# A change to a kernel

A Trainium2 kernel in raw Bass. Each change is traced through the code before it is run; then its result is given, and at the end why.

## The inputs

From the reference program:

~~~python
D_MODEL = 1024
BATCH = 1
SEQ = 1024
DEPTH = 2
N_MIXERS = 3
NORM_EPS = 1e-6
ROPE_THETA = 10000.0
RET_HEADS = 4
RET_QK_DIM = D_MODEL // RET_HEADS
RET_V_DIM = 2 * D_MODEL // RET_HEADS
RET_CHUNK = 128
LRU_WIDTH = -(-(4 * D_MODEL // 3) // 256) * 256
LRU_BLOCKS = 8
LRU_BLOCK_W = LRU_WIDTH // LRU_BLOCKS
LRU_C = 8.0
CONV_WIDTH = 4
SWA_HEAD_DIM = 64
SWA_Q_HEADS = D_MODEL // SWA_HEAD_DIM
SWA_KV_HEADS = 4
SWA_GROUP = SWA_Q_HEADS // SWA_KV_HEADS
SWA_WINDOW = 128
SWA_BLOCK = 128
FFN_HIDDEN = -(-(8 * D_MODEL // 3) // 256) * 256
N_RET = len(range(0, DEPTH, N_MIXERS))
N_LRU = len(range(1, DEPTH, N_MIXERS))
N_SWA = len(range(2, DEPTH, N_MIXERS))
kernel_name = 'hybrid_retention_rglru_swa_sink_decoder'
~~~

The reference program's inputs, by name, type and shape:

~~~text
x: float32 [1, 1024, 1024]
positions: int32 [1, 1024]
mix_norm: float32 [2, 1024]
ffn_norm: float32 [2, 1024]
final_norm: float32 [1024]
ret_w_in: float32 [1, 1024, 6144]
ret_w_out: float32 [1, 2048, 1024]
lru_w_in: float32 [1, 1024, 3072]
lru_conv_w: float32 [1, 4, 1536]
lru_conv_b: float32 [1, 1536]
lru_w_r: float32 [1, 8, 192, 192]
lru_b_r: float32 [1, 8, 192]
lru_w_i: float32 [1, 8, 192, 192]
lru_b_i: float32 [1, 8, 192]
lru_lambda: float32 [1, 1536]
lru_w_out: float32 [1, 1536, 1024]
swa_w_qkv: float32 [0, 1024, 1536]
swa_b_qkv: float32 [0, 1536]
swa_sinks: float32 [0, 16]
swa_w_out: float32 [0, 1024, 1024]
swa_b_out: float32 [0, 1024]
ffn_w_gu: float32 [2, 1024, 5632]
ffn_w_down: float32 [2, 2816, 1024]
~~~

## The kernel

This version passes the check below. Parts that the changes do not touch are left out, as marked.

~~~python
from collections import namedtuple
from contextlib import ExitStack
import concourse.bass as bass
from concourse import mybir
from concourse.alu_op_type import AluOpType as ALU
ACT = mybir.ActivationFunctionType
AX_X = mybir.AxisListType.X
F32 = mybir.dt.float32
F32R = mybir.dt.float32r
I32 = mybir.dt.int32
P = 128
D = 1024
# ... lines 13 to 15 left out
BANK = 512
EPS = 1e-6
HEADS = 4
DK = D // HEADS
DV = 2 * D // HEADS
# ... lines 21 to 30 left out
ITEMS = HEADS * N_CHUNKS
# ... lines 32 to 47 left out
PRODUCTS = 7
F_UNITS, F_MM, F_EV, F_SUMS = 2 * PRODUCTS + 4, 2 * PRODUCTS + 18, 10 + 16, 8
TILES = 4
G_UP = TILES * PRODUCTS
# ... lines 52 to 66 left out
IN_UNITS = 24
OUT_UNITS = 64
PROJECTED = 7 * IN_UNITS
RETENTION = Counts(PROJECTED, PROJECTED, 5 * IN_UNITS, 4 * IN_UNITS, IN_UNITS, 0, 0, 0, 0, 0, IN_UNITS // 2,
                   IN_UNITS // 2)
OUT = RETENTION.after(Counts(OUT_UNITS, OUT_UNITS, 0, 0, 0, 0, 0, 0, 0, 0, OUT_UNITS // 8, OUT_UNITS // 8))
NOTHING = Counts(*[0] * 12)
def counts(pairs, fours):
    return Counts(*(o + p * pairs + f * fours for o, p, f in zip(OUT, OF_PAIR, OF_FOUR)))
RET = -1
FIRST = {RET: NOTHING, 0: counts(0, 0), 1: counts(1, GROUPS_OF_4[0])}
IN_ORDER = ([(kind, h, i) for h, kinds in ((0, "v"), (1, "v"), (0, "qk"), (1, "qk"), (2, "vqk"), (3, "vqk"))
             for kind in kinds for i in ((0, 1) if kind == "v" else (0,))]
            + [("g", h, i) for h in range(HEADS) for i in range(2)])
def in_no(kind, h, i=0):
    return IN_ORDER.index((kind, h, i))
def turned_no(r):
    return sum(IN_ORDER[i][0] in "qk" for i in range(r))
def plain_no(r):
    return r - turned_no(r)
def gate_no(r):
    return r - HEADS * 4
def in_ev(r, e):
    return (EV_FIRST.index((r, e)) if r < 2 else 5 * r + e) + 1
ITEM_PARTS = 4
FIRST_PART = 47
PARTS = {}
for m in range(ITEM_PARTS * ITEMS):
    PARTS.setdefault(FIRST_PART + m * 16 // 9, []).append((m // ITEM_PARTS, m % ITEM_PARTS))
# ... lines 96 to 103 stand in the diff
END_1 = counts(4, sum(GROUPS_OF_4))
def four(layer, g):
    return counts(1 + layer, layer * GROUPS_OF_4[0] + g)
def x_done(nh, s):
    return 5 * TILES + 4 * ((D_A12, D_S4), (D_A22, D_S3))[s // 4][nh] + s % 4 + 1
E_T5, E_T7, E_T6, E_C21, E_C12 = range(5)
UNIT_EV = tuple(range(14)) + (14, 22, 23, 31)
PLACES = [(u, p) for u in range(TILES) for p in range(PRODUCTS)]
PLACES_FIRST = [(u, p) for p in (0, 4, 1, 2, 3) for u in range(2)] + [(u, p) for u in range(2) for p in (5, 6)]
AT = {up: i for i, up in enumerate(PLACES)}
AT_FIRST = {up: i for i, up in enumerate(PLACES_FIRST)}
EV_FIRST = [(0, E_T5), (1, E_T5), (0, E_T7), (0, E_T6), (0, E_C21), (1, E_T7), (1, E_T6), (0, E_C12), (1, E_C21),
            (1, E_C12)]
SUMS_FIRST = [(0, 1), (0, 2), (0, 3), (1, 1), (1, 2), (1, 3), (0, 6), (1, 6)]
FOUR = range(4)
HN_ACT = ([(w, k) for k in FOUR for w in ("Q11h", "q11")] + [(w, k) for k in FOUR for w in ("Q21h", "q21")]
          + [("T1h", 0), ("q12", 0), ("q12", 1), ("T1h", 1), ("T1h", 2), ("q12", 2), ("T1h", 3), ("q12", 3)]
          + [("T3h", k) for k in FOUR] + [("Q22h", k) for k in (0, 1, 3, 2)] + [("T2h", k) for k in FOUR]
          + [("T4h", k) for k in FOUR])
HN_DVE = ([("Q11l", k) for k in FOUR] + [("Q21l", k) for k in FOUR]
          + [("T1", k) for k in FOUR] + [("T1l", 0), ("T1l", 1), ("T3", 0), ("T1l", 2), ("T1l", 3)]
          + [("T3", k) for k in (1, 2, 3)] + [("T2", k) for k in (0, 1, 3, 2)] + [("Q22l", 0)] + [("T3l", k) for k in FOUR]
          + [("Q22l", 1), ("Q22l", 3)] + [("T2l", k) for k in FOUR] + [("Q22l", 2)]
# ... lines 127 to 139 left out
class Tally:
# ... lines 141 to 144 left out
    def end(self, turns):
# ... lines 146 to 154 left out
def build(nc, x, positions, mix_norm, ffn_norm, final_norm, ret_w_in, ret_w_out, lru_w_in, lru_conv_w,
# ... lines 156 to 158 left out
    with ctx:
# ... lines 160 to 226 left out
        o_dram = nc.dram_tensor("attended", (4 * HEADS, P, S), F32, kind="Internal").ap()
# ... lines 228 to 242 left out
        def row_form(h, k, i):
            c = slice(k * 512 + i * P, k * 512 + (i + 1) * P)
            return rows_hi[h][:, c], rows_lo[h][:, c]
        def out_ring(w):
            return wo[w % RING][0][:], wo[w % RING][1][:]
        def bank(e, a=0, n=BANK):
            return ps[:, (e % 8) * BANK + a:(e % 8) * BANK + a + n]
# ... lines 250 to 351 left out
        f_mm, f_ev, f_t, f_sig = sem("f_mm"), sem("f_ev"), sem("f_t"), sem("f_sig")
# ... lines 353 to 368 left out
        def _(sp):
            def x_blocks(first, end):
                for s in range(first, end):
# ... lines 372 to 386 left out
            def in_rows(r):
                kind, h, i = IN_ORDER[r]
                a = {"q": h * DK, "k": D + h * DK, "v": 2 * D + h * DV + i * 2 * P,
                     "g": 2 * D + HEADS * DV + h * DV + i * 2 * P}[kind]
# ... lines 391 to 439 left out
                spilled(r + 1)
                if it:
                    sp.wait_ge(r_ot, 2 * it)
                sp.dma_start(v_raw[:].rearrange("p (d n) -> p d n", d=4),
                             tokens(in_dram[2 * r:2 * r + 4], 4, c * ITEM, ITEM)).then_inc(r_vin, 16)
            def store_o(it):
                h, c = divmod(it, N_CHUNKS)
                sp.wait_ge(r_oc, 2 * it + 2)
                sp.dma_start(tokens(o_dram[4 * h:4 * h + 4], 4, c * ITEM, ITEM),
                             o_raw[:].rearrange("p (d n) -> p d n", d=4)).then_inc(r_ost, 16)
            def load_rows(q):
                half, h = divmod(q, HEADS)
                if q >= 3:
                    sp.wait_ge(r_rl, q - 1 if q > 4 else q - 2)
                else:
                    sp.wait_ge(r_ot, 2 * ITEMS)
                    sp.wait_ge(r_rope, 12 * 2 * HEADS)
                    sp.wait_ge(r_o, 2 * ITEMS)
                sp.wait_ge(r_ost, 16 * N_CHUNKS * (h + 1))
                r = in_no("g", h)
                spilled(r)
                spilled(r + 1)
                for src, dst in zip((o_dram[4 * h:4 * h + 4], in_dram[2 * r:2 * r + 4]), o_and_g(q)):
# ... lines 463 to 469 stand in the diff
                    sp.wait_ge(f_wready, PROJECTED + w - 8 + 1)
                f_load(w % 8, ret_w_out[0][k * P:(k + 1) * P, nh * 512:(nh + 1) * 512])
            def x_again(half):
                for s in range(4 * half, 4 * half + 4):
                    sp.dma_start(X[:, s * D:(s + 1) * D], x[0, s * P:(s + 1) * P, :]).then_inc(x_back[half], 16)
            def retention():
                x_blocks(0, 4)
                rows_0, rows_1 = in_rows(0), in_rows(1)
                for i in (0, 3):
                    f_load(i, rows_0[i])
                    f_load(4 + i, rows_1[i])
                x_blocks(4, SB)
                for i in (1, 2):
                    f_load(i, rows_0[i])
                for i in (1, 2):
                    f_load(4 + i, rows_1[i])
                sp.dma_start(pos[:], positions.to_broadcast([P, S])).then_inc(pos_in, 16)
                sp.dma_start(invf[:], inv_freq).then_inc(pos_in, 16)
                sp.dma_start(mask[:], causal[:, 0:SCORE_N]).then_inc(mask_in, 16)
                sp.dma_start(gam[:].rearrange("p (h n) -> p h n", h=HEADS), decay.rearrange("h p n -> p h n"))\
                  .then_inc(decay_in, 16)
                in_weights(2, 12)
                in_weights(3, 14)
                spill(0)
                spill(1)
                for r in range(2, IN_UNITS):
                    for p in range(PRODUCTS):
                        if p == 2 and r > 2:
                            spill(r - 1)
                        if r == 6 and p == 2:
                            load_v(0)
                            load_qk(0)
                        if p == 5 and r + 2 < IN_UNITS:
                            in_weights(r + 2, PRODUCTS * (r + 1))
                        for it, part in PARTS.get(PRODUCTS * r + p, ()):
                            if part == 1 and it + 1 < ITEMS:
                                load_qk(it + 1)
                            if part == 3:
                                if it + 1 < ITEMS:
                                    load_v(it + 1)
                                store_o(it)
                        if r == IN_UNITS - 2 and p == 6:
                            load_rows(0)
                            load_rows(1)
                            load_rows(2)
                        if r == IN_UNITS - 1 and p == 3:
                            for w in range(4):
                                out_weight(w)
                for w in range(4, 8):
                    out_weight(w)
# ... lines 520 to 531 stand in the diff
            retention()
            def ffn(layer):
                def tile_rows_of(f, u):
                    return [rows(ffn_w_gu[layer], kh, up * FFN + (f + u) * P)
                            for up, kh in ((0, 0), (1, 0), (1, 1), (0, 1))]
                def down_rows(f, nh):
                    return ffn_w_down[layer][f * P:(f + 1) * P, nh * 512:(nh + 1) * 512]
                def tile_ahead(n, f, after_four):
                    for i, src in enumerate(tile_rows_of(f, 0)):
                        if after_four:
                            sp.wait_ge(f_wready, n.units - 2 * PRODUCTS + 2 * D_S3 + 2)
                        else:
                            sp.wait_ge(f_wready, n.units - F_UNITS + 2 * PRODUCTS + i + 1)
                        f_load(i, src)
                def pair(n, f, first=False, last=False):
                    if first:
                        for i, src in enumerate(tile_rows_of(f, 0)):
                            if layer == 0:
                                sp.wait_ge(f_wready, n.units - 8 + i + 1)
                            f_load(i, src)
                    else:
                        tile_ahead(n, f, not last)
                    for i, src in enumerate(tile_rows_of(f, 1)):
# ... lines 555 to 619 left out
            sp.wait_ge(f_mm, LAST_FOUR.mm + G_UP)
# ... lines 621 to 634 left out
            sp.wait_ge(f_mm, LAST.mm + AT[1, 0] + 1)
# ... lines 636 to 650 left out
        def _(pool):
# ... lines 652 to 856 left out
            def out_lower(w):
                hi, lo_ = out_ring(w)
                pool.wait_ge(f_whi, PROJECTED + w + 1)
# ... lines 860 to 866 left out
            pool.wait_ge(f_mm, LAST_FOUR.mm + G_UP)
# ... lines 868 to 900 left out
        def _(pe):
            def free(e):
                pe.wait_ge(psum_free, e - 7)
            def three(o, l_hi, l_lo, r_hi, r_lo, start, stop, begins=False, onto=False):
                m = nc.tensor.matmul(o, l_hi, r_hi, start=start, stop=False, skip_group_check=onto)
                if begins:
                    m.then_inc(w_begun, 1)
                nc.tensor.matmul(o, l_hi, r_lo, start=False, stop=False, skip_group_check=onto)
                return nc.tensor.matmul(o, l_lo, r_hi, start=False, stop=stop, skip_group_check=onto)
            def rows_unit(j, u, kh, banks):
                pe.wait_ge(w_ready, u + 1)
                for kk in range(4):
                    w = slice((j % RING) * 512 + kk * P, (j % RING) * 512 + (kk + 1) * P)
                    for hf in range(2):
                        r = slice((kh * 4 + kk) * S + hf * 512, (kh * 4 + kk) * S + (hf + 1) * 512)
                        m = three(bank(banks[hf]), w_hi[:, w], w_lo[:, w], h_hi[:, r], h_lo[:, r],
# ... lines 917 to 919 left out
            def cols_unit(j, u, k, nk, l_hi, l_lo, at, e0, base, ready=None):
                pe.wait_ge(w_ready, u + 1)
                w = slice((j % RING) * 512, (j % RING + 1) * 512)
                for s in range(SB):
# ... lines 924 to 928 left out
                    m = three(bank(e0 + s), l_hi[:, c:c + P], l_lo[:, c:c + P], w_hi[:, w], w_lo[:, w],
# ... lines 930 to 936 left out
            def out_by_halves(n, nk, u0, at, ready, between):
                for half in range(2):
                    for nh in range(2):
                        for k in range(nk):
# ... lines 941 to 943 left out
                            w_h, w_l = out_unit(j)
                            for i in range(4):
# ... lines 946 to 951 left out
                                m = three(bank(b), *at(half * 4 + i, k), w_h, w_l,
# ... lines 953 to 956 left out
            def norm_and_tile(u0, banks):
# ... lines 958 to 974 left out
                def products(i):
# ... lines 976 to 984 left out
                    m = three(bank(banks[hf]), w_hi[:, w], w_lo[:, w], h_hi[:, r], h_lo[:, r],
# ... lines 986 to 1042 left out
            def product(n, u, p, at=AT, there=lambda k: None):
                j, form = at[u, p], H_OF[p]
                w_h, w_l = f_unit(j)
                pe.wait_ge(f_wready, n.units + j + 1)
                for k in range(4):
                    there(k)
                    w, r = slice(k * P, (k + 1) * P), h_cut(form, k)
                    m = three(f_bank(u, p), w_h[:, w], w_l[:, w], H_hi[:, r], H_lo[:, r],
                              p < 4 and k == 0, k == 3, onto=p >= 4)
                m.then_inc(f_mm, 1)
# ... lines 1053 to 1114 left out
            def ffn(layer):
# ... lines 1116 to 1124 left out
                def down(n, nh, k, s, w, added=None, first=False):
# ... lines 1126 to 1132 left out
                    w_h, w_l = f_unit(2 * PRODUCTS + (2 * nh + k if w is None else 2 * k + nh), w is not None)
                    return three(ps[:, b * BANK:(b + 1) * BANK], fa_hi[:, at:at + P], fa_lo[:, at:at + P],
                                 w_h, w_l, k == 0, k == CT - 1)
# ... lines 1136 to 1144 left out
                def down_product(n, p):
                    for j in range(2):
                        w_h, w_l = f_unit(G_UP + 2 * p + j)
                        pe.wait_ge(f_wready, n.units + G_UP + 2 * p + j + 1)
                        pe.wait_ge(f_ready, n.rdy + (2 * p + j + 1 if p < 2 else D_RDY[p]))
                        for i in range(4):
# ... lines 1151 to 1155 left out
                            m = three(ps[:, b * BANK:(b + 1) * BANK], fa_hi[:, at:at + P], fa_lo[:, at:at + P],
                                      w_h, w_l, j == 0 and D_ONTO[p] is None, j == 1, onto=D_ONTO[p] is not None)
                            if j or i == 3:
                                m.then_inc(f_mm, 1)
                def pair(n, first=False, last=False):
# ... lines 1161 to 1166 left out
                    if last:
                        for k in range(CT):
                            pe.wait_ge(f_wready, n.units + 2 * PRODUCTS + 2 * k + 2)
                            for s in range(4):
                                acted(n, k, s)
                                for nh in range(2):
                                    m = down(n, nh, k, s, True)
                                    if k == CT - 1:
                                        m.then_inc(f_mm, 1)
                        for s in range(4, SB):
                            for nh in range(2):
# ... lines 1178 to 1180 left out
                                m.then_inc(f_mm, 1)
                        return
                    for nh in range(2):
                        for k in range(CT):
                            pe.wait_ge(f_wready, n.units + 2 * PRODUCTS + 2 * nh + k + 1)
                            for s in range(SB):
# ... lines 1187 to 1189 left out
                                if k or s == SB - 1:
                                    m.then_inc(f_mm, 1)
# ... lines 1192 to 1201 left out
            def in_product(r, p):
# ... lines 1203 to 1214 left out
                w_h, w_l = f_unit(j)
                pe.wait_ge(f_wready, j + 1)
                for k in range(4):
                    w, h = slice(k * P, (k + 1) * P), h_cut(form, k)
                    m = three(in_bank(r, p), w_h[:, w], w_l[:, w], H_hi[:, h], H_lo[:, h],
                              p < 4 and k == 0, k == 3, onto=p >= 4)
                m.then_inc(f_mm, 1)
            def keys_and_scores(it):
# ... lines 1223 to 1229 left out
                if c < N_CHUNKS - 1:
                    for d in range(2):
                        for blk in range(CHUNK):
                            at = d * ITEM + blk * P
                            m = nc.tensor.transpose(bank(4, (d * CHUNK + blk) * P, P), k_raw[:, at:at + P], ident[:])
                    m.then_inc(r_keys, 1)
                at = 0
                for blk, n in SCORES:
                    for d in range(2):
                        k_h, k_l = item_rows((ik_hi, ik_lo), d, blk)
                        q = slice(d * ITEM + blk * P, d * ITEM + blk * P + n)
                        m = three(bank(5, at, n), k_h, k_l, iq_hi[:, q], iq_lo[:, q], d == 0, d == 1)
                    at += n
                m.then_inc(r_scored, 1)
            def values_turned(it):
# ... lines 1245 to 1249 left out
                for blk in range(CHUNK):
                    for d in range(4):
                        m = nc.tensor.transpose(bank(4 + blk, d * P, P),
                                                v_raw[:, d * ITEM + blk * P:d * ITEM + (blk + 1) * P], ident[:])
                    m.then_inc(r_vt, 1)
            def outputs_and_state(it):
# ... lines 1256 to 1260 left out
                for blk in range(CHUNK):
                    o = bank(4 + blk)
                    for key in range(blk + 1):
                        a = KEYS_AT[key] + (blk - key) * P
                        m = three(o, sc_hi[:, a:a + P], sc_lo[:, a:a + P], half_of(iv_hi, key), half_of(iv_lo, key),
                                  key == 0, c == 0 and key == blk)
                    if c:
                        for d in range(2):
                            m = three(o, *item_rows((iq_hi, iq_lo), d, blk), half_of(st_hi, d), half_of(st_lo, d),
                                      False, d == 1)
                    m.then_inc(r_o, 1)
                if c == N_CHUNKS - 1:
                    return
                for d in range(2):
                    for blk in range(CHUNK):
                        m = three(bank(6 + d), *item_rows((kt_hi, kt_lo), d, blk), half_of(iv_hi, blk),
                                  half_of(iv_lo, blk), c == 0 and blk == 0, blk == CHUNK - 1, onto=c > 0)
                    m.then_inc(r_s, 1)
            def outputs_turned(it):
                for blk in range(CHUNK):
                    pe.wait_ge(r_on, 2 * it + blk + 1)
                    for d in range(4):
                        m = nc.tensor.transpose(bank(4 + blk, d * P, P),
                                                o_part[:, blk * 512 + d * P:blk * 512 + (d + 1) * P], ident[:])
                    m.then_inc(r_ot, 1)
# ... lines 1286 to 1292 stand in the diff
                        pe.wait_ge(r_rl, half * HEADS + h + 1)
                    for i in range(4):
                        if w == 0:
                            if i == 0:
# ... lines 1297 to 1314 stand in the diff
            pe.wait_ge(ident_ready, 2)
            pe.wait_ge(vec_in, 16 * 7)
            nc.tensor.transpose(ps[:, 0:P], vec[:], ident[:]).then_inc(vec_T, 1)
            for i in range(7):
                transposes(RET, i)
            pe.wait_ge(cols_ready, 1)
            first_products(RET)
            for r in range(2, IN_UNITS):
                for p in range(PRODUCTS):
                    in_product(r, p)
                    for it, part in PARTS.get(PRODUCTS * r + p, ()):
                        if part == 0:
                            keys_and_scores(it)
                        elif part == 1:
                            values_turned(it)
                        elif part == 2:
                            outputs_and_state(it)
                        else:
                            outputs_turned(it)
            out_rows()
            ffn(0)
            def lru_into(u0, base, e0, first=False):
                for tile in range(GT):
# ... lines 1338 to 1342 left out
            def lru_gates(g, base, e0, u_hi, u_lo):
                pe.wait_ge(wri_ready, 2 * g + 2)
                for hf in range(2):
# ... lines 1346 to 1351 left out
                    def meets(tile, kt, start, stop):
                        for m_i in range(2):
# ... lines 1354 to 1356 left out
                            m = three(bank(e), *operands(tile, m_i, kt), start, stop)
                            if stop:
                                m.then_inc(psum_full, 1)
                    def halves_meet():
                        for m_i in range(2):
                            a_w, a_wl, a_u, a_ul = operands(0, m_i, 1, slice(0, 64))
                            b_w, b_wl, b_u, b_ul = operands(2, m_i, 1, slice(64, P))
                            a, b = bank(event(0, m_i)), bank(event(2, m_i))
# ... lines 1365 to 1399 left out
            for first, n in ((0, 4), (4, 2), (6, 2)):
                for k in range(GT):
# ... lines 1402 to 1405 left out
                    for s in range(first, first + n):
# ... lines 1407 to 1410 left out
                        m = three(bank(e), a_hi[:, c:c + P], a_lo[:, c:c + P], w_hi[:, w], w_lo[:, w],
# ... lines 1412 to 1431 left out
        def _(act):
# ... lines 1433 to 1441 left out
            def root(first, end, turn):
                act.wait_ge(n_var, turn)
                nc.scalar.activation(rstd[:, first:end], ssq[:, first:end],
# ... lines 1445 to 1524 left out
            def multiplied(n, j):
                act.wait_ge(f_mm, n.mm + UNIT_EV[j - 3] + 1)
            def first_term(n, u, at=AT):
                act.wait_ge(f_mm, n.mm + at[u, 0] + 1)
                nc.scalar.activation(r3(u % 2), f_bank(u, 0), ACT.Copy).then_inc(f_t, 1)
            def silu_1(n, u, at=AT):
                act.wait_ge(f_mm, n.mm + at[u, 4] + 1)
# ... lines 1532 to 1548 left out
            def norm_by_halves_act(layer, ahead=lambda w: None):
# ... lines 1550 to 1552 left out
                (_, _, turn_a), (_, _, turn_b) = norm_turns(0 if layer == RET else n)
# ... lines 1554 to 1564 left out
                def unit(j):
                    act.wait_ge(f_mm, c.mm + j - 3 + 1)
# ... lines 1567 to 1603 left out
                        upper(H_Q11, k)
                    plain(0)
                    plain(1)
                    for k in (0, 1, 2):
                        upper(H_Q21, 4 + k)
                    plain(2)
                    plain(3)
                    upper(H_Q21, 7)
                    first_term(c, 0, AT_FIRST)
                    for s in (6, 7):
                        act.wait_ge(x_in[s], 16)
                        square_rows(s, 0, t_b[:, t_cut(s - 4)])
                    for k in FOUR:
                        plain(4 + k)
                    unit(3)
                    first_term(c, 1, AT_FIRST)
                    scaled_last()
                    act.wait_ge(n_sq, SB)
                    from_sum(H_T1, 0, t_a, "T1")
                    q_12(0)
                    q_12(1)
                    from_sum(H_T1, 1, t_a, "T1")
                else:
# ... lines 1627 to 1633 stand in the diff
                            added(act, n, half, s)
# ... lines 1635 to 1641 stand in the diff
                    ahead(48)
                    for k in FOUR:
                        from_bank(H_hi[:, h_cut(H_Q11, k)], k)
                        if k == 0:
                            act.wait_ge(n_sq, sq + 8)
                        from_bank(t_q[:, t_cut(k)], k)
                        ahead(49 + k)
                    for s in range(4, SB):
                        added(act, n, 0, s)
                        square_rows(s, 0, r3(s))
                    ahead(55)
                    for k in FOUR:
                        from_bank(H_hi[:, h_cut(H_Q21, k)], 4 + k)
                        if k == 0:
                            act.wait_ge(n_sq, sq + 12)
                        from_bank(r3(4 + k), 4 + k)
                        ahead(56 + k)
                    ahead(OUT_UNITS)
                    if layer == 0:
                        for j in range(3):
                            w_round_first(c, j)
                    for s in range(4, SB):
                        added(act, n, 1, s)
# ... lines 1665 to 1694 left out
                for u in range(2):
                    if layer == RET:
                        act.wait_ge(f_mm, AT_FIRST[u, 4] + 1)
# ... lines 1698 to 1703 left out
            def in_first_term(r):
                act.wait_ge(f_mm, PRODUCTS * r + 1)
                act.wait_ge(r_spill[r % 2], 64 * (r // 2))
                nc.scalar.activation(r3(r % 2), in_bank(r, 0), ACT.Copy).then_inc(f_t, 1)
            def in_first_quarter(r):
                act.wait_ge(f_mm, PRODUCTS * r + 5)
# ... lines 1710 to 1725 left out
            def item_keys(it):
                if it % N_CHUNKS < N_CHUNKS - 1:
                    act.wait_ge(r_keys, chunks_before(it) + 1)
                    nc.scalar.activation(kt_hi[:], bank(4), ACT.Copy).then_inc(r_kth, 1)
# ... lines 1730 to 1734 left out
            def item_values(it):
                act.wait_ge(decay_in, 16)
                for blk in range(CHUNK):
                    act.wait_ge(r_vt, 2 * it + blk + 1)
                    nc.scalar.activation(half_of(iv_hi, blk), bank(4 + blk), ACT.Copy, scale=decayed(it, blk, 0))\
                        .then_inc(r_vh, 1)
            def item_squares(it):
                act.wait_ge(r_ost, 16 * it)
                for blk in range(CHUNK):
                    act.wait_ge(r_o, 2 * it + blk + 1)
                    nc.scalar.activation(o_raw[:, blk * 512:(blk + 1) * 512], bank(4 + blk), ACT.Square,
                                         scale=decayed(it, blk, 1), accum_out=ssq[:, blk:blk + 1]).then_inc(r_osq, 1)
                act.wait_ge(r_osq, 2 * it + 2)
                nc.scalar.activation(rstd[:, 0:CHUNK], ssq[:, 0:CHUNK], ACT.Sqrt, bias=eps, scale=1.0 / DV)\
                    .then_inc(r_root, 1)
                if it % N_CHUNKS < N_CHUNKS - 1:
                    for d in range(2):
                        act.wait_ge(r_s, 2 * chunks_before(it) + d + 1)
                        nc.scalar.activation(half_of(st_hi, d), bank(6 + d), ACT.Copy).then_inc(r_sth, 1)
            def item_turned(it):
                for blk in range(CHUNK):
                    act.wait_ge(r_ot, 2 * it + blk + 1)
                    nc.scalar.activation(o_raw[:].rearrange("p (d n) -> p d n", d=4)[:, :, blk * P:(blk + 1) * P],
                                         bank(4 + blk).rearrange("p (d n) -> p d n", d=4), ACT.Copy).then_inc(r_oc, 1)
# ... lines 1759 to 1765 stand in the diff
                    act.wait_ge(r_ot, 2 * ITEMS)
                    act.wait_ge(r_rope, 12 * 2 * HEADS)
                elif w == 1:
                    act.wait_ge(r_ost, 16 * ITEMS)
                elif w == 2:
                    act.wait_ge(f_mm, PROJECTED - 1)
                else:
                    act.wait_ge(f_mm, PROJECTED + w - 2)
                act.wait_ge(f_in[w % 8], 16 * (IN_UNITS // 2 + w // 8 + 1))
                nc.scalar.activation(out_ring(w)[0], f_in_raw(w % 8), ACT.Copy).then_inc(f_whi, 1)
            def projected():
                for j in range(11, 17):
                    act.wait_ge(f_mm, j - 2)
                    if j < 14:
                        w_round_first(NOTHING, j)
                    else:
                        tile_round(NOTHING, j)
                for r in range(2, IN_UNITS):
                    kind = IN_ORDER[r][0]
                    for p in range(PRODUCTS):
                        j = PRODUCTS * r + p
                        if p == 0:
                            in_first_term(r)
                        if j + 3 < PROJECTED:
                            act.wait_ge(f_mm, j + 1)
# ... lines 1791 to 1822 left out
            def out_ahead(end, done=[3]):
                for w in range(done[0], end):
                    if w in ROWS_AT:
                        rows_upper(ROWS_AT[w])
                    out_round(w)
                done[0] = max(done[0], end)
# ... lines 1829 to 1849 left out
            def ffn(layer):
                def pair(n, last=False):
                    def ahead(j):
                        if last and 2 * PRODUCTS <= j < F_UNITS:
                            if j >= 2 * PRODUCTS + CT:
                                multiplied(n, j - CT)
                            w_round(n, j, True)
                        elif j < F_UNITS:
                            multiplied(n, j)
                            w_round(n, j)
                        elif not last:
                            multiplied(n, j)
                            w_round(n, j)
                    act.wait_ge(f_mm, n.mm)
                    w_round(n, 2)
                    first_term(n, 0)
                    ahead(3)
                    ahead(4)
                    ahead(5)
                    ahead(6)
                    silu_1(n, 0)
                    ahead(7)
                    ahead(8)
                    ahead(9)
# ... lines 1874 to 1876 left out
                    ahead(10)
                    act_round(n, 0, 1)
                    for j in (11, 12, 13):
                        ahead(j)
                    silu_1(n, 1)
                    ahead(14)
                    ahead(15)
                    if last:
                        ahead(16)
                        ahead(17)
# ... lines 1887 to 1889 left out
                    for j in (18, 19) if last else (16, 17, 18, 19):
                        ahead(j)
                def group(n, last=False):
                    def used(j):
                        if j < G_UP:
                            act.wait_ge(f_mm, n.mm + j + 1)
                        else:
                            act.wait_ge(f_mm, d_mm(n, (j - G_UP) // 2, (j - G_UP) % 2))
                    def ahead(j):
                        if last and j >= G_UNITS:
                            return
                        used(j - 3)
                        if j < G_UP:
                            tile_round(n, j)
                        elif j < G_UNITS:
                            down_round(n, (j - G_UP) // 2, (j - G_UP) % 2)
                        else:
                            tile_round(n.after(OF_FOUR), j - G_UNITS)
# ... lines 1908 to 1911 left out
                    def upper_both(form):
                        act.wait_ge(f_mm, d_mm(n, form - 2, 1))
# ... lines 1914 to 1918 left out
                    act.wait_ge(f_mm, n.mm)
                    tile_round(n, 2)
                    for u in range(TILES):
                        b = PRODUCTS * u
                        first_term(n, u)
                        for j in range(3, 7):
                            ahead(b + j)
                        silu_1(n, u)
                        for j in range(7, 10):
                            ahead(b + j)
                        upper(D_A12 if u >= 2 else D_A11, u % 2)
                        silu_2(n, u)
                    for form in (D_S2, D_S1, D_S3, D_A22, D_S4):
                        ahead(G_UP + 2 * form - 1)
                        ahead(G_UP + 2 * form)
                        upper_both(form)
                    for j in range(G_UNITS - 1, G_UNITS + 2):
                        ahead(j)
# ... lines 1937 to 1969 left out
            def gate_chain(g, base, e0, y_hi, early=0):
                def gates(i):
                    tile = GATE_TILES[i % GT]
                    full(base + e0 + 2 * i)
                    nc.scalar.activation(r_buf[i], bank(e0 + 2 * i), ACT.Sigmoid,
# ... lines 1975 to 1978 left out
                    nc.scalar.activation(i_buf[i % 3], bank(e0 + 2 * i + 1), ACT.Sigmoid,
# ... lines 1980 to 2034 left out
            for s, _, turn in norm_turns(4):
# ... lines 2036 to 2049 left out
        def _(dve):
# ... lines 2051 to 2057 left out
            def inverse_root(n, first, end, turn):
                if n == 0:
                    dve.wait_ge(n_sq_dve, end)
                dve.wait_ge(n_sq, end if n == 0 else 16 * n - 8 + (2 * end if n % 2 else 12 if first else 16))
                TT(ssq[:, first:end], ssq[:, first:end], ssq[:, 8 + first:8 + end], ALU.add).then_inc(n_var, 1)
                dve.wait_ge(n_root, turn)
                nc.vector.reciprocal(rstd[:, first:end], rstd[:, first:end]).then_inc(n_rstd, 1)
# ... lines 2065 to 2128 left out
            def add(e, le, s, nh):
                c = slice(s * D + nh * 512, s * D + (nh + 1) * 512)
                full(e)
                TT(X[:, c], bank(le), X[:, c], ALU.add).then_inc(psum_free, 1)
            def norm_by_halves(layer):
                g0 = C_MIX if layer == RET else C_FFN + layer * 8
                fulls, n = 16 * (layer + 1), 0 if layer == RET else 2 * layer + 1
                (_, _, turn_a), (_, _, turn_b) = norm_turns(n)
# ... lines 2137 to 2145 left out
                def adds(half, nh):
                    for i in range(4):
                        e = by_halves(n, nh, half * 4 + i)
                        if layer == 0:
                            out_add(half, nh, i)
# ... lines 2151 to 2232 left out
                plain(H_Q22, 0, 12, "Q22h")
                for k in FOUR:
                    lower(H_T3, k, t_b, "T3h")
                plain(H_Q22, 1, 13, "Q22h")
                plain(H_Q22, 3, 15, "Q22h")
                for k in FOUR:
                    lower(H_T2, k, t_a, "T2h")
                plain(H_Q22, 2, 14, "Q22h")
                t_4(0)
                t_4(1)
                for k in FOUR:
                    dve.wait_ge(hn_dve, hn_at(HN_DVE, "T4", k, layer))
                    lower(H_T4, k, t_a, "T4h")
                    if k == 0:
                        first_sum(layer, 0, E_T5)
                    if k < 2:
                        t_4(k + 2)
            def first_sum(layer, u, e):
                n, p = FIRST[layer], {E_T5: 1, E_T7: 2, E_T6: 3}[e]
                dve.wait_ge(f_mm, n.mm + AT_FIRST[u, p] + 1)
                if e == E_T5:
                    dve.wait_ge(f_t, n.t + u + 1)
                else:
# ... lines 2256 to 2262 stand in the diff
                else:
                    dve.wait_ge(psum_full, 8 * half + 4 * nh + i + 1)
                at = (4 * half + i) * D + nh * 512
                TT(X[:, at:at + 512], bank(i + (4 if w == 31 else 0)), X[:, at:at + 512], ALU.add).then_inc(psum_free, 1)
            def in_sum(r, e):
                p = (1, 2, 3)[e]
                t = r3(r % 2)
                dve.wait_ge(f_mm, PRODUCTS * r + p + 1)
                if e:
                    dve.wait_ge(f_ev, in_ev(r, e - 1))
                else:
                    dve.wait_ge(f_t, r + 1)
                TT(t, in_bank(r, p), t, ALU.add).then_inc(f_ev, 1)
            def in_less(r, e, mm):
                c = in_parts(r)[1 if e == E_C21 else 2]
                dve.wait_ge(f_mm, mm)
                dve.wait_ge(f_ev, in_ev(r, E_T6))
                if r >= 2:
                    dve.wait_ge(r_spill[(r - 1) % 2], 64 * ((r - 1) // 2 + 1))
                TT(c, r3(r % 2), in_bank(r, 1 if e == E_C21 else 2), ALU.subtract).then_inc(f_ev, 1)
            def first_pair_up():
                def less_(u, e):
                    in_less(u, e, AT_FIRST[u, 5 if e == E_C21 else 6] + 1)
# ... lines 2286 to 2294 left out
            def turned(r, first, end):
# ... lines 2296 to 2300 left out
                def one(n, out, a, b, op, needs=0):
                    if first < n <= end:
# ... lines 2303 to 2305 left out
                if first == 0:
# ... lines 2307 to 2309 left out
                    dve.wait_ge(f_mm, PRODUCTS * r + 5)
# ... lines 2311 to 2331 left out
            def item_keys(it):
                dve.wait_ge(mask_in, 16)
                dve.wait_ge(r_scored, it + 1)
                TT(score[:], bank(5, 0, SCORE_N), mask[:], ALU.mult).then_inc(r_mask, 1)
                if it % N_CHUNKS < N_CHUNKS - 1:
                    dve.wait_ge(r_kth, chunks_before(it) + 1)
                    TT(kt_lo[:], bank(4), kt_hi[:].bitcast(F32), ALU.subtract).then_inc(r_kt, 1)
# ... lines 2339 to 2343 left out
            def item_values(it):
                for blk in range(CHUNK):
                    dve.wait_ge(r_vh, 2 * it + blk + 1)
                    STT(half_of(iv_lo, blk), bank(4 + blk), decayed(it, blk, 0), half_of(iv_hi, blk).bitcast(F32),
                        ALU.mult, ALU.subtract).then_inc(r_v, 1)
            def item_outputs(it):
# ... lines 2350 to 2352 left out
                for blk in range(CHUNK):
                    TS(half_of(o_part, blk), bank(4 + blk), decayed(it, blk, 1), rstd[:, blk:blk + 1],
                       ALU.mult, ALU.mult).then_inc(r_on, 1)
                if it % N_CHUNKS < N_CHUNKS - 1:
                    for d in range(2):
                        n = 2 * chunks_before(it) + d + 1
                        dve.wait_ge(r_sth, n)
                        TT(half_of(st_lo, d), bank(6 + d), half_of(st_hi, d).bitcast(F32), ALU.subtract)\
                            .then_inc(r_st, 1)
            def rows_gated(q):
                o, g = o_and_g(q)
                dve.wait_ge(r_rin[ROWS_IN[q]], 32 * ROWS_IN[:q + 1].count(ROWS_IN[q]))
                TT(o, o, g, ALU.mult).then_inc(r_gated, 1)
            def rows_lower(q):
                dve.wait_ge(r_rh, q + 1)
                TT(rows_lo[q % HEADS][:], o_and_g(q)[0], rows_hi[q % HEADS][:].bitcast(F32), ALU.subtract)\
                    .then_inc(r_rl, 1)
            def projected():
                first_pair_up()
                for r in range(2, IN_UNITS):
                    turn = IN_ORDER[r][0] in "qk"
                    for p in range(PRODUCTS):
# ... lines 2375 to 2382 left out
                                turned(r, 2, 6)
                        elif p == 6:
                            in_less(r, E_C12, j + 1)
                        turn_arguments(r, p)
                        if j == FIRST_PART - 1:
                            item_lower(0)
                        for it, part in PARTS.get(j, ()):
                            if part == 0:
                                item_keys(it)
                            elif part == 1:
                                item_values(it)
                            elif part == 2:
                                item_outputs(it)
                            elif it + 1 < ITEMS:
                                item_lower(it + 1)
                        if p == 6 and turn:
                            turned(r, 6, 9)
                        if p == 0 and IN_ORDER[r - 1][0] in "qk":
                            turned(r - 1, 9, 12)
                        if r == IN_UNITS - 1:
                            if p in (2, 3):
                                rows_gated(p - 2)
                            elif p == 5:
# ... lines 2406 to 2421 stand in the diff
                n = FIRST[layer]
                def multiplied(u, p):
                    dve.wait_ge(f_mm, n.mm + AT_FIRST[u, p] + 1)
                def up_1(u):
                    multiplied(u, 5)
                    dve.wait_ge(f_ev, ev_at(n, u, E_T6, True))
                    if u:
                        dve.wait_ge(f_act, n.act + 1)
                    TT(r3(6), r3(u), f_bank(u, 1), ALU.subtract).then_inc(f_ev, 1)
                def act_1(u):
                    dve.wait_ge(f_ev, ev_at(n, u, E_C21, True))
                    dve.wait_ge(f_sig, n.sig + u + 1)
                    TT(r3(2 + u), r3(2 + u), r3(6), ALU.mult).then_inc(f_act, 1)
                def gate_2(u):
                    multiplied(u, 6)
                    TT(r3(7), r3(u), f_bank(u, 2), ALU.subtract).then_inc(f_ev, 1)
                def act_2(u):
                    dve.wait_ge(f_sig, n.sig + 2 + u + 1)
                    TT(r3(4 + u), r3(4 + u), r3(u), ALU.mult).then_inc(f_act, 1)
                def split(u, half):
                    at = u * S + half * 512
                    dve.wait_ge(f_rounded, n.rnd + 2 * u + half + 1)
                    TT(fa_lo[:, at:at + 512], r3((2, 4)[half] + u), fa_hi[:, at:at + 512].bitcast(F32), ALU.subtract)\
# ... lines 2445 to 2462 left out
            def ffn(layer):
                def tile(n, u, split, behind=lambda: None):
                    evs = n.ev + 5 * u
                    def multiplied(p):
                        dve.wait_ge(f_mm, n.mm + AT[u, p] + 1)
# ... lines 2468 to 2491 left out
                def pair(n, first=False, last=False, between=lambda: None):
# ... lines 2493 to 2500 left out
                    for nh in range(2):
                        for s in range(SB):
                            dve.wait_ge(f_mm, n.mm + 2 * PRODUCTS + nh * 9 + s + 2)
                            f_add(s, nh, s)
                def group(n, amid=lambda: None):
# ... lines 2506 to 2529 left out
                    def adds(p):
                        hf, nh = D_TO[p]
                        for i in range(4):
                            dve.wait_ge(f_mm, d_mm(n, p, 1, i))
# ... lines 2534 to 2689 left out
            step.end(GROUPS - 1)
# ... lines 2691 to 2713 left out
            for s in range(SB):
                for nh in range(2):
                    dve.wait_ge(f_mm, LAST.mm + 2 * PRODUCTS + 2 * s + nh + 1)
# ... lines 2717 to 2723 left out
def constants():
    import numpy as np
    freq = np.float32(10000.0) ** (-np.arange(P, dtype=np.float32) * np.float32(2.0) / np.float32(DK))
    log_gamma = np.log1p(-(2.0 ** (-5.0 - np.arange(HEADS, dtype=np.float64))))
# ... lines 2728 to 2748 left out
~~~

## The check

Each version is built for the chip and then run in the instruction-level simulator with its race detector on. The run must end, and the outputs must be finite and agree with the reference within bounds. A version can fail by a data race, a semaphore race, a deadlock, NaN or inf, wrong values, a read of memory that it has not written, or a refusal by the build. The simulator fills memory that was never written with NaN and refuses most reads of bytes that still belong to an earlier tile.

## Change 1, to the kernel above

~~~diff
--- before.py
+++ after.py
@@ -96,8 +96,10 @@
 def chunks_before(it):
     return it // N_CHUNKS * (N_CHUNKS - 1) + it % N_CHUNKS
 TURNS = {44: range(4), 51: range(4, 8)}
+def out_place(w):
+    return (0, w // 4 % 2, w // 8, w % 4) if w < 32 else (1, w // 16 % 2, w // 4 % HEADS, w % 4)
 ROWS_IN = (0, 1, 2, 0, 1, 0, 1, 0)
-ROWS_AT = {5: 2, 9: 3, 22: 4, 26: 5, 30: 6, 35: 7}
+ROWS_AT = {8: 2, 14: 3, 20: 4, 24: 5, 28: 6, 35: 7}
 END_0 = counts(1, GROUPS_OF_4[0])
 LAST_FOUR = counts(1, GROUPS_OF_4[0] - 1)
 NEXT_TO_LAST, LAST = counts(2, sum(GROUPS_OF_4)), counts(3, sum(GROUPS_OF_4))
@@ -463,7 +465,8 @@
                     sp.dma_start(dst.rearrange("p (d n) -> p d n", d=4), tokens(src, 4, half * 512, 512))\
                       .then_inc(r_rin[ROWS_IN[q]], 16)
             def out_weight(w):
-                nh, k = w // 16 % 2, w % 16
+                _, nh, h, k = out_place(w)
+                k += 4 * h
                 if w < 8:
                     sp.wait_ge(f_wready, PROJECTED - (0 if w >= 4 else PRODUCTS))
                 else:
@@ -520,12 +523,12 @@
                 spill(IN_UNITS - 1)
                 load_rows(3)
                 for w in range(8, OUT_UNITS):
-                    if w in (10, 18, 32, 36):
-                        load_rows({10: 4, 18: 5, 32: 6, 36: 7}[w])
-                    if w == 14:
+                    if w in (18, 24, 30, 33):
+                        load_rows({18: 4, 24: 5, 30: 6, 33: 7}[w])
+                    if w == 18:
                         sp.wait_ge(r_rl, 3)
                         x_again(0)
-                    if w == 42:
+                    if w == 38:
                         sp.wait_ge(r_rl, 7)
                         x_again(1)
                     out_weight(w)
@@ -1286,7 +1289,8 @@
             def out_rows():
                 last = IN_UNITS - 1
                 for w in range(OUT_UNITS):
-                    half, nh, h, k = w // 32, w // 16 % 2, w // 4 % HEADS, w % 4
+                    half, nh, h, k = out_place(w)
+                    first, end = h + k == 0, (h, k) == (HEADS - 1, 3)
                     w_h, w_l = out_ring(w)
                     pe.wait_ge(f_wready, PROJECTED + w + 1)
                     if nh == 0 and k == 0:
@@ -1297,18 +1301,18 @@
                                 pe.wait_ge(r_c11, plain_no(last) + 1)
                             else:
                                 pe.wait_ge(f_ev, in_ev(last, (None, E_C21, E_C12, E_T6)[i]))
-                        elif w == 16:
+                        elif w == 4:
                             if i < 2:
                                 pe.wait_ge(r_oc, 2 * ITEMS)
                             else:
                                 pe.wait_ge(r_st, 2 * (N_CHUNKS - 1) * HEADS)
-                        elif w % 16 == 0:
+                        elif first:
                             pe.wait_ge(psum_free, (w - 32) // 2 + i + 1)
-                        m = three(bank(i + (4 if w // 16 == 1 else 0)), *row_form(h, k, i), w_h, w_l,
-                                  w % 16 == 0, w % 16 == 15)
+                        m = three(bank(i + (4 if nh > half else 0)), *row_form(h, k, i), w_h, w_l,
+                                  first, end)
                         if i == 3:
                             m.then_inc(f_mm, 1)
-                        elif w % 16 == 15:
+                        elif end:
                             m.then_inc(psum_full, 2 if i == 2 else 1)
                     for i in TURNS.get(w, ()):
                         transposes(0, i)
@@ -1627,7 +1631,7 @@
                     if layer == 1:
                         for j in range(3):
                             w_round_first(c, j)
-                    ahead(20)
+                    ahead(31)
                     load_sqrt()
                     for half in range(2):
                         for s in range(4):
@@ -1635,7 +1639,7 @@
                             if half:
                                 act.wait_ge(n_sq, sq + s + 1)
                             square_rows(s, half, junk(s))
-                            ahead(22 + 2 * s if half == 0 else 37 + s)
+                            ahead(32 + s if half == 0 else 37 + s)
                         ahead(36)
                     ahead(41)
                     root(0, 4, turn_a)
@@ -1759,7 +1763,7 @@
             def rows_upper(q):
                 half, h = divmod(q, HEADS)
                 act.wait_ge(r_gated, q + 1)
-                act.wait_ge(f_mm, PROJECTED + 20 + 4 * h if half else PROJECTED - (0 if h >= 2 else 4))
+                act.wait_ge(f_mm, PROJECTED + 8 * h + 8 if half else PROJECTED - (0 if h >= 2 else 4))
                 nc.scalar.activation(rows_hi[h][:], o_and_g(q)[0], ACT.Copy).then_inc(r_rh, 1)
             def out_round(w):
                 if w == 0:
@@ -2256,7 +2260,7 @@
                     dve.wait_ge(f_ev, ev_at(n, u, E_T5 if e == E_T7 else E_T7, True))
                 TT(r3(u), f_bank(u, p), r3(u), ALU.add).then_inc(f_ev, 1)
             def out_add(half, nh, i):
-                w = 32 * half + 16 * nh + 15
+                w = ((27, 31), (47, 63))[half][nh]
                 dve.wait_ge(x_back[half], 64)
                 if i == 3:
                     dve.wait_ge(f_mm, PROJECTED + w + 1)
@@ -2406,16 +2410,12 @@
                                 rows_lower(0)
                 rows_lower(1)
             def out_rows():
-                for q in (2, 3):
+                for q in range(2, 7):
                     rows_gated(q)
                     rows_lower(q)
-                for i in range(4):
-                    out_add(0, 0, i)
-                for q in (4, 5, 6):
-                    rows_gated(q)
-                    rows_lower(q)
-                for i in range(4):
-                    out_add(0, 1, i)
+                for nh in range(2):
+                    for i in range(4):
+                        out_add(0, nh, i)
                 rows_gated(7)
                 rows_lower(7)
             def first_tiles_up(layer):
~~~

### Trace

1. Hunks in order.
 - `out_place(w)` is new and `ROWS_AT` gets new keys: unit order of the output projection, and where ACT makes rows 2..7.
 - `out_weight`: DRAM rows and columns of `ret_w_out`.
 - SP loop: places of `load_rows(4..7)` and `x_again(0/1)` (o/g buffers, `X`, `r_rin`, `x_back`).
 - PE `out_rows`: bank, start/stop, `psum_full`, and the free-bank waits.
 - ACT norm: `ahead` arguments.
 - `rows_upper`: the `f_mm` wait guarding `rows_hi[h]`.
 - `out_add`: the `w` in the `f_mm` wait and in the bank choice.
 - DVE `out_rows`: adds of half 0 now come after rows 2..6.

2. `out_place`.
 - w=0..3 gives (0,0,0,k), w=4..7 gives (0,1,0,k), w=8..11 gives (0,0,1,k), w=27 gives (0,0,3,3), w=28..31 gives (0,1,3,k).
 - For w≥32 it is the old formula: 32..47 nh 0, 48..63 nh 1.
 - Each (half, nh, h, k) occurs once. `out_weight` forms `k += 4 * h`, 0..15, then slices `k*P` and `nh*512`, the weight block PE expects. At w=20: nh=1, h=2, k=0, so row block 8, columns 512..1023. In bounds.
 - The ring (`out_ring(w)`) and staging (`w % 8`) still go by w, so their waits are unaffected.

3. PE groups.
 - `first = h + k == 0` is true at w=0, 4, 32, 48; `end` at 27, 31, 47, 63.
 - Banks: `i + (4 if nh > half else 0)` gives 4..7 only for half 0, nh 1; half 1 gives 0..3 for both nh. That equals the old placement.
 - Half 0 keeps eight groups open, one per bank. Does one start clear another's bits? The Trainium skill's PSUM page gives the cleared zone as the written 2 KiB bank times quadrants, and these groups lie in eight different banks. No clash.

4. Banks taken at w=4, twelve units earlier than before. Are they free?
 - Banks 4 and 5: last read by `item_turned` on ACT, which increments `r_oc`; PE waits `r_oc >= 2 * ITEMS`, all of them.
 - Banks 6 and 7: last read by DVE into `st_lo`, after ACT's `r_sth`; PE waits `r_st >= 2 * (N_CHUNKS - 1) * HEADS`, also the total.
 - Can this wait hang? `out_round(1)` already waits for `r_ost >= 16 * ITEMS`, whose stores wait on `r_oc`. Unit 4 needs nothing newer.
 - Banks 0..3 at w=0 keep their waits. w=32 waits `psum_free >= i+1`, the add of (0,0,i); w=48 waits 9+i, the add of (1,0,i).

5. `psum_full` and `out_add`.
 - At each end unit i=0,1,2 add 1,1,2, four in all. Ends come in order (0,0), (0,1), (1,0), (1,1), matching `8 * half + 4 * nh + i + 1`.
 - For i=3 the table gives w=27, 31, 47, 63, so `f_mm` is waited to PROJECTED+28, +32, +48, +64, each the i=3 increment of that end unit.
 - `bank(i + (4 if w == 31 else 0))` picks 4..7 for (0,1) alone. DVE may read banks 0..3 during units 28..31, while PE writes only 4..7. No collision.

6. Reuse of `rows_hi[h]`/`rows_lo[h]`.
 - The last half-0 use of h is unit 8h+7. `rows_upper(4+h)` waits for PROJECTED + 8h + 8: +8, +16, +24, +32, exactly its completion.
 - `rows_lower` writes the low half after `r_rh >= q+1`, behind that wait.
 - PE reads new rows after `r_rl >= half*4+h+1`, asked at `nh == 0 and k == 0`: w=0, 8, 16, 24, 32, 36, 40, 44. The nh=1 units of half 0 follow their nh=0 units on the same queue, so they are covered.

7. Row input buffers, `ROWS_IN = (0,1,2,0,1,0,1,0)`.
 - Load 4 waits `r_rl >= 2` (q=1 spent), load 5 waits 4 (q=3), load 6 waits 5 (q=4), load 7 waits 6 (q=5). Each previous holder is consumed before its buffer is refilled.
 - `rows_gated(q)` waits 32 times the uses so far. No second pair is in flight on one `r_rin` before the first is consumed, so counts cannot mix.
 - `x_again(0)` still waits `r_rl >= 3` and `x_again(1)` still 7. The overlay addresses are in lines left out, but these guards and their order against load 4 and load 7 are the same.

8. Deadlock over ACT, DVE, SP and PE, first part.
 - Round 8: `rows_upper(2)` needs `r_gated` 3, loaded in `retention`. Round 14: q=3, loaded before SP's w=8.
 - SP at w=18: load 4 needs `r_rl` 2; `x_again(0)` needs 3, given by q=2 at round 8.
 - Round 20: q=4 needs load 4 (SP w=18) and `f_mm` +8; round 19 already asked +17.
 - Round 24: q=5 needs load 5 (SP w=24, `r_rl` 4, given by q=3 at round 14) and +16.
 - Round 28: q=6 needs load 6 at SP w=30. SP gets there after weight 29, which waits `f_wready` +22, and ACT has done rounds through 27. `f_mm` +24 needs units through 23, where the highest row wait is `r_rl` 3. Open.
 - DVE takes q=2..6 in order, each lower following the ACT copy just placed.

9. Deadlock, where the adds moved.
 - ACT does `ahead(31)`, rounds to 30, including q=6. DVE then passes `rows_lower(6)` and reaches the adds.
 - `added` for nh 0 presumably needs the adds of (0,0), behind unit 27, whose round is done. Its body is left out.
 - Then `ahead(32 + s)` makes rounds 31, 32, 33, 34, waiting `f_mm` +29, +30, +31, +32. Unit 31 needs only round 31, so +32 arrives.
 - `ahead(36)` meets `rows_upper(7)` at 35: `r_gated` 8 needs DVE through `out_add(0,1,3)`. Those adds need `f_mm` +32 and `x_back[0]`, neither waiting on round 35. Load 7 is issued at SP w=33, needing `r_rl` 6, given by q=5. Closed.
 - Round 35 waits +33: unit 32 needs `r_rl` 5 and `psum_free` up to 4, both earlier on DVE.
 - For nh 1, `added` needs the adds of unit 31, already done. Would placing `ahead(31)` before the squares block unit 31? No, since round 31 comes with s=0 of the first pass.

10. Second half.
 - SP w=38: `x_again(1)` needs `r_rl` 7, reached on DVE before any add. Load 7 at 33 comes before it.
 - PE unit 44 needs `r_rl` 8, given by `rows_lower(7)` after ACT's q=7 at round 35. The transposes at 44 and 51, `ahead(41)` and `ahead(48)` keep their order in the unaltered second half.

11. `junk(s)` is left out. The nh=0 squares now fall later, beside load 7 in buffer 0; before, they fell beside loads 4 and 5 in buffers 1 and 0, and beside live `rows_hi`. The printed lines show a new neighbour, `x_again(1)`, whose `r_rl` 7 DVE now gives before any add.

12. Weighing. The riskiest new access is the overwrite of `rows_hi[h]` by rows of half 1; `PROJECTED + 8 * h + 8` closes it. The next is the early use of banks 4..7 at w=4, closed by the moved `r_oc` and `r_st` waits. All counts agree and every wait chain unwinds. What remains is in unseen Pool, `added` and `junk` lines. The forecast is a pass.

Verdict before the run: it passes the check (chance of passing: 90 in 100).

### Result

The version passed the check. It also gave the right result on a Trainium2 chip.

## Why change 1 passed

A near version deadlocked:

~~~text
DeadlockException: Deadlock detected!
simulate(): machine quiescent with 53 timeline(s) still parked — deadlock:
  core 0 I-14347: parked on SemWait { wait: SyncWait { sync_type: semaphore, id: 169, ant_name: Some("r_gated"), wait_mode: sem_ge_imm, wait_value: Some(5), wait_reg: None }, receive_overhead_ns: 4 }
  core 0 I-17644: parked on SemWait { wait: SyncWait { sync_type: semaphore, id: 119, ant_name: Some("psum_full"), wait_mode: sem_ge_imm, wait_value: Some(1), wait_reg: None }, receive_overhead_ns: 7 }
[cut]
~~~

From that version to this one:

~~~diff
--- before.py
+++ after.py
@@ -2411,14 +2411,10 @@
                 rows_lower(1)
             def out_rows():
-                for q in (2, 3):
+                for q in range(2, 7):
                     rows_gated(q)
                     rows_lower(q)
-                for i in range(4):
-                    out_add(0, 0, i)
-                for q in (4, 5, 6):
-                    rows_gated(q)
-                    rows_lower(q)
-                for i in range(4):
-                    out_add(0, 1, i)
+                for nh in range(2):
+                    for i in range(4):
+                        out_add(0, nh, i)
                 rows_gated(7)
                 rows_lower(7)
~~~

The place that could most easily have broken is the order of DVE's `out_rows` against the new unit order. With `out_place`, the groups of half 0, nh 0 end only at w=27, so `psum_full` first rises there.

ACT reaches unit 27's round only after `rows_upper(4)` and `rows_upper(5)`, at `ROWS_AT` keys 20 and 24. These wait `r_gated` 5 and 6, which DVE gives by `rows_gated(4)` and `rows_gated(5)`.

`for q in range(2, 7):` puts those products, and q=6 for round 28, ahead of every `out_add`. Only `rows_gated(7)` stays behind, and its round, 35, comes after the rounds of all half-0 units.

The near version kept `out_add(0, 0, i)` after q=3. Its message shows one instruction parked on `r_gated` 5, which is `rows_upper(4)`'s `act.wait_ge(r_gated, q + 1)`, and another on `psum_full` 1, likely DVE's `out_add(0, 0, 0)`. DVE waits for unit 27, PE for the later weights, ACT for DVE.

The rule comes from the code and the message: on one in-order queue, a wait must not stand before the increment that its own fulfilment needs.

The trace in hindsight. The forecast was right. Steps 8 and 9 decided it: q=2..6 before the adds, and row 7 behind adds that need only `f_mm` up to +32. The near message confirms that this order matters.

Recounted: group ends 27, 31, 47, 63; `rows_upper` waits +8, +16, +24, +32; load 6 behind weight 29's wait of +22; rounds 31 to 34 waiting +29 to +32. All agree.



Step 9's "presumably" about `added`, step 7's overlay addresses and step 11's `junk(s)` rested on left-out lines. The pass settles them for this run in the simulator, and the separate chip run gave the right result.

To carry over. When accumulation groups are reordered so that they end later, check that every operand those groups still need is produced before the in-order queue that makes it waits for a group's end.
